# A change to a kernel

A Trainium2 kernel in Tile. Each change is traced through the code before it is run; then its result is given, and at the end why.

## The inputs

From the reference program:

~~~python
D_MODEL = 1024
BATCH = 1
SEQ = 512
DEPTH = 2
GRID_W = 64
CTX_LEN = 256
NORM_EPS = 1e-6
N_MOD = 6
POOL_WINDOWS = (2, 4, 8, 16)
POOL_GROUP = 64
POOL_WIDTH = POOL_GROUP * len(POOL_WINDOWS)
N_HEADS = 8
N_KV_HEADS = 2
HEAD_DIM = 64
Q_PER_KV = N_HEADS // N_KV_HEADS
ATTN_WIDTH = N_HEADS * HEAD_DIM
KV_WIDTH = N_KV_HEADS * HEAD_DIM
Q_BLOCK = 128
ROPE_THETA = 10000.0
HG_HEADS = 4
HG_DK = 64
HG_DV = 64
HG_WIDTH = HG_HEADS * HG_DK
HG_CHUNK = 16
D_FF = ((8 * D_MODEL + 3 * 256 - 1) // (3 * 256)) * 256
IN_SIZES = (POOL_WIDTH,
            ATTN_WIDTH, KV_WIDTH, KV_WIDTH,
            HG_WIDTH, HG_WIDTH,
            HG_WIDTH, HG_WIDTH,
            HG_WIDTH,
            D_MODEL, D_MODEL, D_MODEL)
IN_WIDTH = sum(IN_SIZES)
IN_SPLITS = tuple(int(s) for s in np.cumsum(IN_SIZES)[:-1])
kernel_name = "hybrid_pool_gqa_hgrn2_dit_trunk"
_drawn_inputs = setup_inputs
def setup_inputs(seed: int = 0) -> dict:
    key = jax.random.key(seed)
    ks = jax.random.split(key, 24)
    f32 = jnp.float32
    nrm = lambda k, shape, s: jax.random.normal(k, shape, f32) * s
    return {
        'x': nrm(ks[0], (BATCH, SEQ, D_MODEL), 1.0),
        'c': nrm(ks[1], (BATCH, D_MODEL), 1.0),
        'ctx': nrm(ks[2], (BATCH, CTX_LEN, D_MODEL), 1.0),
        'c_ctx': nrm(ks[3], (D_MODEL,), 1.0),
        'w_ada': nrm(ks[4], (DEPTH, D_MODEL, N_MOD * D_MODEL), 0.5 * D_MODEL ** -0.5),
        'b_ada': nrm(ks[5], (DEPTH, N_MOD * D_MODEL), 0.01),
        'norm1_w': 1.0 + nrm(ks[6], (DEPTH, D_MODEL), 0.02),
        'w_in': nrm(ks[7], (DEPTH, D_MODEL, IN_WIDTH), D_MODEL ** -0.5),
        'pool_w': nrm(ks[8], (DEPTH, len(POOL_WINDOWS), POOL_GROUP, POOL_GROUP), POOL_GROUP ** -0.5),
        'pool_scale': 1.0 + nrm(ks[9], (DEPTH, POOL_WIDTH), 0.1),
        'q_norm_w': 1.0 + nrm(ks[10], (DEPTH, HEAD_DIM), 0.02),
        'k_norm_w': 1.0 + nrm(ks[11], (DEPTH, HEAD_DIM), 0.02),
        'hg_lb_logits': nrm(ks[12], (DEPTH, 2, HG_WIDTH), 0.5),
        'hg_norm_w': 1.0 + nrm(ks[13], (DEPTH, HG_DV), 0.02),
        'w_branch_pool': nrm(ks[14], (DEPTH, POOL_WIDTH, D_MODEL), POOL_WIDTH ** -0.5),
        'w_branch_attn': nrm(ks[15], (DEPTH, ATTN_WIDTH, D_MODEL), ATTN_WIDTH ** -0.5),
        'w_branch_hg': nrm(ks[16], (DEPTH, HG_WIDTH, D_MODEL), HG_WIDTH ** -0.5),
        'w_out': nrm(ks[17], (DEPTH, D_MODEL, D_MODEL), D_MODEL ** -0.5),
        'norm2_w': 1.0 + nrm(ks[18], (DEPTH, D_MODEL), 0.02),
        'w_ffn_in': nrm(ks[19], (DEPTH, D_MODEL, 2 * D_FF), D_MODEL ** -0.5),
        'w_ffn_out': nrm(ks[20], (DEPTH, D_FF, D_MODEL), D_FF ** -0.5),
    }
def setup_inputs(seed=0):
    import zlib
    import numpy as np
    out = dict(_drawn_inputs(seed))
    spreads = {}
    factors = {'ctx': 5.298,
     'b_ada': 3.652,
     'norm1_w': 6.532,
     'pool_scale': 2.673,
     'q_norm_w': 8.0,
     'k_norm_w': 8.0,
     'hg_norm_w': 8.0,
     'norm2_w': 6.79}
    for name, (base, spread) in spreads.items():
        noise = np.random.default_rng([zlib.crc32(name.encode()), seed]).standard_normal(out[name].shape)
        drawn = base * np.exp(spread * noise) if base else spread * noise
        out[name] = jnp.asarray(drawn.astype(out[name].dtype))
    for name, factor in factors.items():
        out[name] = (out[name] * factor).astype(out[name].dtype)
    return out
~~~

## The kernel

This version passes the check below. Parts that the changes do not touch are left out, as marked.

~~~python
from collections import deque
from contextlib import ExitStack
from itertools import chain
import numpy as np
import concourse.bass as bass
import concourse.tile as tile
from concourse import mybir
from concourse._compat import with_exitstack
F32 = mybir.dt.float32
F32R = mybir.dt.float32r
U8 = mybir.dt.uint8
AF = mybir.ActivationFunctionType
ALU = mybir.AluOpType
AX = mybir.AxisListType
P = 128
D = 1024
KD = D // P
LC = 256
LX = 512
T = LC + LX
DEPTH = 2
EPS = 1e-6
NCH = T // P
DFF = 2816
NJ = DFF // P
JG = ((0, 8), (8, 7), (15, 7))
LEVELS = (1, 2, 4, 8, 16, 32, 64)
WINDOWS = (2, 4, 8, 16)
PADW = 800
PC0, PX0 = 8, 280
NB_ADA = 48
VECW = 48 + 8 + 8 + 2 + 1 + 1 + 1
O_B, O_N1, O_N2, O_PS, O_QN, O_KN, O_HN = 0, 48, 56, 64, 66, 67, 68
O_LB = DEPTH * VECW
PACE = {'hn': 3.5, 'gap': (6.4, 10.2), 'hg': (2.9, 2.6), 'att': (1.7, 1.5), 'head': (2.0, 0.6), 'last': (1.5, 1.2), 'tail': (7.0, 5.0)}
class Trunk:
    def __init__(self, ctx, tc, a):
        self.ctx, self.tc, self.nc, self.a = ctx, tc, tc.nc, a
        self.uid = 0
        self.fq = deque()
        self.side = deque()
        self.credit = 0.0
        self.ahead = 0
        self.pooled = []
        self.pend, self.after = iter(()), lambda: None
    def nm(self, s):
        self.uid += 1
        return f"{s}_{self.uid}"
    def t(self, pool, shape, dt, tag, bufs=None):
        kw = {} if bufs is None else {"bufs": bufs}
        return pool.tile(list(shape), dt, tag=tag, name=self.nm(tag), **kw)
    def pool(self, name, bufs=1, side=None):
        return self.tc.tile_pool(name=name, bufs=bufs, side=side)
    def queue(self, g):
        self.fq.append(g)
        return g
    def fill(self, us):
        self.side_step()
        self.credit += us
        while self.credit > 0 and self.fq:
            try:
                self.credit -= next(self.fq[0])
            except StopIteration:
                self.fq.popleft()
        self.credit = min(self.credit, 0.0)
    def side_step(self, all=False):
        while self.side:
            try:
                next(self.side[0])
                if not all:
                    return
            except StopIteration:
                self.side.popleft()
    def finish(self, g=None):
        while self.fq and (g is None or g in self.fq):
            for _ in self.fq[0]:
                pass
            self.fq.popleft()
        self.credit = 0.0
    @staticmethod
    def now(g):
        try:
            while True:
                next(g)
        except StopIteration as e:
            return e.value
    def setup(self):
        nc, tc, ctx = self.nc, self.tc, self.ctx
        self.cp = ctx.enter_context(self.pool("const"))
        self.hp = ctx.enter_context(self.pool("h"))
        self.wp = ctx.enter_context(self.pool("w", bufs=3))
        self.pa = ctx.enter_context(tc.tile_pool(name="pa", bufs=4, space=bass.MemoryType.PSUM))
        self.pgs = ctx.enter_context(ExitStack())
        self.pg = self.pgs.enter_context(tc.tile_pool(name="pg", bufs=2, space=bass.MemoryType.PSUM))
        self.wide = True
        self.dp = ctx.enter_context(tc.tile_pool(name="dr", bufs=1, space=bass.MemoryType.DRAM))
        cp = self.cp
        self.cact = self.t(cp, [P, KD, 32], F32, "cact")
        nc.sync.dma_start(out=self.cact, in_=self.a["cT"])
        nc.scalar.activation(self.cact, self.cact, AF.Silu)
        self.vec = self.t(cp, [P, DEPTH * VECW + 8], F32, "vec")
# ... lines 102 to 129 left out
        self.hnw = [self.t(cp, [P, 1], F32, f"hnw{l}") for l in range(DEPTH)]
        for l in range(DEPTH):
            nc.vector.tensor_scalar(out=self.hnw[l], in0=self.v(l, O_HN, 1), scalar1=0.5, scalar2=0.0, op0=ALU.mult, op1=ALU.add)
    def v(self, l, off, n):
        return self.vec[:, l * VECW + off:l * VECW + off + n]
    def ada_group(self, pool, l, fs, bufs, step):
        nc = self.nc
        n = 4 // len(fs)
        ps = self.t(self.pa, [P, P], F32, "att")
# ... lines 139 to 158 left out
        yield 0.2
    def mod_add(self, l, f0, n, src, nv):
        b = self.v(l, O_B, 48)[:, f0:f0 + n].unsqueeze(2).to_broadcast([P, n, nv])
        self.nc.vector.tensor_tensor(out=self.mod[l][:, f0:f0 + n, 0:nv], in0=src, in1=b, op=ALU.add)
    def mod_derive(self, l, f0, n, nv):
        i, d0 = f0 // 8, f0 % 8
        m = self.mod[l][:, f0:f0 + n, 0:nv]
        if i in (1, 4):
            w = self.v(l, O_N1 if i == 1 else O_N2, 8)[:, d0:d0 + n].unsqueeze(2).to_broadcast([P, n, nv])
            self.nc.vector.scalar_tensor_tensor(out=self.A[l][i // 4][:, d0:d0 + n, 0:nv], in0=m, scalar=1.0, in1=w, op0=ALU.add, op1=ALU.mult)
        if i == 2:
            self.nc.vector.tensor_scalar(out=self.g1h[l][:, d0:d0 + n, 0:nv], in0=m, scalar1=0.5, scalar2=0.0, op0=ALU.mult, op1=ALU.add)
    def ada_rows(self, pool, l):
# ... lines 172 to 176 left out
        for f in range(NB_ADA):
# ... lines 178 to 187 left out
            yield
    def with_ada(self, g):
        i = 0
        while True:
            try:
                yield next(g)
            except StopIteration as e:
                return e.value
            if i % 2 == 0:
                yield next(self.ada, 0.0)
            i += 1
    def load_w(self, src, shape, pool=None, tag=""):
        nc = self.nc
        pool = pool or self.wp
        with self.tc.high_priority(self.ahead):
            raw = self.t(self.wp, shape, F32, "raw", bufs=2)
            nc.sync.dma_start(out=raw, in_=src)
            hi = self.t(pool, shape, F32R, tag + "hi")
            nc.scalar.copy(hi, raw)
            lo = self.t(pool, shape, F32R, tag + "lo")
            nc.vector.tensor_sub(lo, raw, hi.bitcast(F32))
        return hi, lo
    def segs(self, full):
        return ((0, LC), (LC, T)) if full else ((LC, T),)
    def acc(self, segs):
        if self.wide:
            c0 = segs[0][0]
            return Acc([(c0, T, self.t(self.pg, [P, 1024], F32, "g")[:, 256 + c0:])])
        return Acc([(s0, s1, self.t(self.pg, [P, 512], F32, "g")[:, 0:s1 - s0]) for s0, s1 in segs])
    def mm3(self, ps, whi, wlo, xhi, xlo, segs, first, last):
        nc = self.nc
        for i, (w, x) in enumerate(((whi, xhi), (wlo, xhi), (whi, xlo))):
            for s0, s1 in segs:
                nc.tensor.matmul(ps.part(s0, s1), w, x[:, s0:s1], start=(first and i == 0), stop=(last and i == 2))
    def gemm_h(self, w, segs):
        hi, lo = w
        ps = self.acc(segs)
        for kk in range(KD):
            self.mm3(ps, hi[:, kk, :], lo[:, kk, :], self.h[0][kk], self.h[1][kk], segs, kk == 0, kk == KD - 1)
            yield 3 * sum(s1 - s0 for s0, s1 in segs) / 2370.0
        return ps
    def split(self, hi, lo, src):
        self.nc.scalar.copy(hi, src)
        self.nc.vector.tensor_sub(lo, src, hi.bitcast(F32))
    def rsqrt(self, out, ps, tmp, eng=None):
        nc = self.nc
        eng = eng or nc.vector
        nc.scalar.activation(out, ps, AF.Abs_reciprocal_sqrt, bias=self.eps)
        eng.scalar_tensor_tensor(out=tmp, in0=ps, scalar=EPS, in1=out, op0=ALU.add, op1=ALU.mult)
        eng.scalar_tensor_tensor(out=tmp, in0=tmp, scalar=-0.5, in1=out, op0=ALU.mult, op1=ALU.mult)
        eng.scalar_tensor_tensor(out=out, in0=tmp, scalar=1.5, in1=out, op0=ALU.add, op1=ALU.mult)
    def new_h(self):
        self.h = [[self.t(self.hp, [P, T], F32R, f"h{i}{d}") for d in range(KD)] for i in range(2)]
    def norm(self, x, A, B, g0, g1, pool, nb=4, order=range(KD)):
        nc = self.nc
        n = g1 - g0
        acc = self.t(pool, [P, n], F32, "nacc")
        for d in order:
            if d == order[0]:
                nc.scalar.activation(acc, x[d][:, g0:g1], AF.Square)
            else:
                sq = self.t(pool, [P, n], F32, "nsq", bufs=nb)
# ... lines 250 to 254 left out
        for s0, s1 in parts:
            ps = self.t(self.pa, [P, 512], F32, "att")
            o = slice(s0 - g0, s1 - g0)
            nc.tensor.matmul(ps[:, :s1 - s0], self.onesd, acc[:, o], start=True, stop=True)
            tmp = self.t(pool, [P, s1 - s0], F32, "nsq", bufs=nb)
            self.rsqrt(r[:, o], ps[:, :s1 - s0], tmp)
        yield
        hi, lo = self.h
        for d in range(KD):
            if d > 0 and d % 2 == 0:
                yield
            for s0, s1 in parts:
# ... lines 267 to 269 left out
                nc.scalar.activation(hi[d][:, s0:s1], tm, AF.Identity, bias=B[:, d, v:v + 1])
                if d % 2 == 0:
                    nc.vector.scalar_tensor_tensor(out=lo[d][:, s0:s1], in0=tm, scalar=B[:, d, v:v + 1], in1=hi[d][:, s0:s1].bitcast(F32), op0=ALU.add, op1=ALU.subtract)
                else:
                    nc.scalar.activation(tm, tm, AF.Identity, bias=B[:, d, v:v + 1])
                    nc.gpsimd.tensor_sub(lo[d][:, s0:s1], tm, hi[d][:, s0:s1].bitcast(F32))
    def headnorm(self, dst, src, c0, w, pool, tag, tagr):
        nc = self.nc
        sq = self.t(pool, [P, T], F32, tag, bufs=2 if tag == tagr else None)
        nc.scalar.activation(sq[:, c0:], src[:, c0:], AF.Square)
        self.fill(PACE['hn'])
        r = self.t(pool, [P, T], F32, tagr, bufs=2 if tag == tagr else None)
        for s0, s1 in self.segs(c0 == 0):
            ps = self.t(self.pa, [P, 512], F32, "att")
            n = s1 - s0
            nc.tensor.matmul(ps[:, :n], self.blk, sq[:, s0:s1], start=True, stop=True)
            self.rsqrt(r[:, s0:s1], ps[:, :n], sq[:, s0:s1])
        nc.vector.scalar_tensor_tensor(out=dst[:, c0:], in0=src[:, c0:], scalar=w, in1=r[:, c0:], op0=ALU.mult, op1=ALU.mult)
    def rope_lat(self, q, pool, tag):
        nc = self.nc
        sh = self.t(pool, [P, T], F32, tag, bufs=2)
        nc.vector.stream_shuffle(sh[:, LC:], q[:, LC:], [i ^ 16 for i in range(32)])
        nc.gpsimd.tensor_mul(sh[:, LC:], sh[:, LC:], self.rope[:, 1])
        nc.vector.tensor_mul(q[:, LC:], q[:, LC:], self.rope[:, 0])
        nc.vector.tensor_add(q[:, LC:], q[:, LC:], sh[:, LC:])
    def vproj(self, l, ws, side):
        nc = self.nc
        with self.pool("vw", side=side) as vp:
            hi = self.t(vp, [P, KD, 384], F32R, "vhi")
            lo = self.t(vp, [P, KD, 384], F32R, "vlo")
            for i in range(3):
                raw = self.t(self.wp, [P, KD, P], F32, "raw", bufs=2)
                with self.tc.high_priority(self.ahead):
                    nc.sync.dma_start(out=raw, in_=ws[i])
                    s = slice(i * P, i * P + P)
                    nc.scalar.copy(hi[:, :, s], raw)
                    nc.vector.tensor_sub(lo[:, :, s], raw, hi[:, :, s].bitcast(F32))
            for tt in (2, 3, 4, 5, 0, 1):
                ps = self.t(self.pa, [P, 512], F32, "att")
                c = slice(tt * P, tt * P + P)
                for kk in range(KD):
# ... lines 311 to 315 left out
                nc.scalar.copy(self.Vv[:, tt, :], ps[:, 256:384])
    def hgrn_proj(self, l, ws, full, hp, out):
        nc = self.nc
        c0 = 0 if full else LC
# ... lines 320 to 325 left out
        ps = yield from self.gemm_h(self.load_w(ws[2], [P, KD, P]), self.segs(full))
        q = self.t(hp, [P, T], F32, "hq")
        for s0, s1, a in ps:
            nc.scalar.copy(q[:, s0:s1], a)
        out.append(q)
    def hgrn(self, l, p, kkq, full, hp, bo):
        nc = self.nc
        c0 = 0 if full else LC
        ch0 = c0 // P
        F = PACE['hg'][l]
# ... lines 336 to 344 left out
        AT = self.t(hp, [P, 2, NCH, P], F32, "AT")
        def plain(X):
            return lambda ph, c: X[ph, c * P:(c + 1) * P]
        def pick(X, s0, n, h, ph=slice(0, P)):
            a = X[ph, 0, s0:s0 + n]
            return bass.AP(a.tensor, a.offset, [a.ap[0], (2 * h, n // (2 * h)), (T + h, 2), (1, h)])
# ... lines 351 to 365 left out
        K = self.t(hp, [P, T], F32, "K")
# ... lines 367 to 374 left out
        for li, h in enumerate(LEVELS):
# ... lines 376 to 378 left out
            def upd(X, e, s0, b):
                x = X[:, s0:].rearrange("p (n e h) -> p n e h", e=2, h=h)[:, :, e, :]
                n0 = s0 // (2 * h)
                nc.vector.tensor_tensor(out=x, in0=x, in1=b[:, n0:].unsqueeze(2).to_broadcast([P, nb - n0, h]), op=ALU.mult)
            def grow():
                upd(k[:, 0], 0, 0, two[:, 0, :, 1])
                upd(k[:, 1], 1, 0, two[:, 1, :, 0])
                upd(qq[:, 1], 1, c0, two[:, 0, :, 0])
                upd(qq[:, 0], 0, c0, two[:, 1, :, 1])
                nc.vector.tensor_mul(nxt, two[:, :, :, 0], two[:, :, :, 1])
            mk = self.masks[:, li, :].unsqueeze(1)
            K = self.t(hp, [P, T], F32, "K")
# ... lines 391 to 400 left out
        for dirn, src in ((0, k[:, 0]), (1, k[:, 1])):
# ... lines 402 to 408 left out
        for g in ((0, 2), (2, 4), (4, 5)):
            for dirn in range(2):
# ... lines 411 to 414 left out
                for i in range(*g):
                    c, nx = order[i], order[i + 1]
                    for hd in range(2):
# ... lines 418 to 420 left out
                        else:
                            nc.vector.scalar_tensor_tensor(out=st[ph, dirn, nx, ph], in0=st[ph, dirn, c, ph], scalar=dec[ph, dirn, c:c + 1], in1=pt[ph, i - g[0], ph], op0=ALU.mult, op1=ALU.add)
            self.fill(1.5)
        o = self.t(hp, [P, T], F32, "K")
        for g0 in range(ch0, NCH, 4):
            g = range(g0, min(g0 + 4, NCH))
            pt = self.t(self.pa, [P, 4, P], F32, "att")
            for i, c in enumerate(g):
                sl = slice(c * P, (c + 1) * P)
                nc.tensor.matmul(pt[:, i, :], st[:, 0, c, :], qq[:, 1, sl], start=True, stop=False)
                nc.tensor.matmul(pt[:, i, :], st[:, 1, c, :], qq[:, 0, sl], start=False, stop=False)
                for hd in range(2):
                    nc.tensor.matmul(pt[64 * hd:64 * hd + 64, i, :], self.Vt[:, c, p * P + 64 * hd:p * P + 64 * hd + 64], AT[:, hd, c, :], start=False, stop=True)
            n = len(g)
            nc.scalar.copy(o[:, g0 * P:(g0 + n) * P], pt[:, :n].rearrange("p c t -> p (c t)"))
        on = self.t(hp, [P, T], F32, "K")
        self.headnorm(on, o, c0, self.hnw[l], hp, "Q", "f")
        nc.vector.tensor_mul(on[:, c0:], on[:, c0:], self.hg_gate[p][:, c0:])
        self.split(bo[0][p][:, c0:], bo[1][p][:, c0:], on[:, c0:])
    def poolmix(self, l, t, w, full, pool):
        nc = self.nc
        ps = yield from self.gemm_h(self.load_w(w, [P, KD, P]), self.segs(full))
        u = self.t(pool, [P, PADW], F32, "pu", bufs=2)
        a2 = self.t(pool, [P, PADW], F32, "pa")
        a4 = self.t(pool, [P, PADW], F32, "pb")
        b = 0 if full else PX0 - 16
        n = PADW
        nc.gpsimd.memset(u[:, b:], 0.0)
        segs = (((0, LC), PC0), ((LC, T), PX0)) if full else (((LC, T), PX0),)
        for (s0, s1), o in segs:
            nc.scalar.copy(u[:, o:o + s1 - s0], ps.part(s0, s1))
        self.side.append(self.windows(t, u, a2, a4, b, full, segs, pool))
        sc = self.v(l, O_PS, 2)[:, t:t + 1]
        self.pooled.append((t, u, sc, segs))
    def windows(self, t, u, a2, a4, b, full, segs, pool):
# ... lines 456 to 474 left out
        for ph, s in halves:
            for (s0, s1), o in segs:
# ... lines 477 to 480 left out
                yield
    def poolout(self, t, bo):
        nc = self.nc
        t, u, sc, segs = self.pooled.pop(0)
        self.side_step(True)
        yield 1.3
        for (s0, s1), o in segs:
            m = s1 - s0
            pt = self.t(self.pa, [P, 512], F32, "att")
            nc.tensor.matmul(pt[:, :m], self.poolw[:, t, :], u[:, o:o + m], start=True, stop=True)
            nc.scalar.activation(bo[0][t][:, s0:s1], pt[:, :m], AF.Copy, scale=sc)
            nc.vector.scalar_tensor_tensor(out=bo[1][t][:, s0:s1], in0=pt[:, :m], scalar=sc, in1=bo[0][t][:, s0:s1].bitcast(F32), op0=ALU.mult, op1=ALU.subtract)
    def attn_setup(self, ap):
        nc = self.nc
        self.qs2 = [[self.t(ap, [P, T], F32R, f"qs2{i}{o}") for o in range(2)] for i in range(2)]
        self.kl = [[self.t(ap, [P, T], F32R, f"kl{kv}{o}") for o in range(2)] for kv in range(2)]
        for o in range(2):
            pl = slice(64 - 64 * o, 128 - 64 * o)
            for i in range(2):
                nc.gpsimd.memset(self.kl[i][o][pl, :].bitcast(F32), 1.0)
                nc.gpsimd.memset(self.qs2[i][o][pl, :].bitcast(F32), 0.0)
        self.m2 = self.t(ap, [P, 2, 32], F32, "m2")
        nc.gpsimd.memset(self.m2, 0.0)
        self.kv = [None, None]
    def attn_kv(self, kv, k, ap):
        nc = self.nc
        ko = slice(64 * kv, 64 * kv + 64)
        khh = self.t(ap, [P, T], F32R, f"khh{kv}")
        for o in (kv, 1 - kv):
            nc.scalar.copy(khh[64 * o:64 * o + 64, :], k[ko, :])
        for o in (kv, 1 - kv):
            nc.vector.tensor_sub(self.kl[kv][o][64 * o:64 * o + 64, :], k[ko, :], khh[ko, :].bitcast(F32))
        self.kv[kv] = khh
    def attn_max(self, p, q, full, ap):
        nc = self.nc
        c0 = 0 if full else LC
# ... lines 517 to 527 left out
        self.head = (s, mx)
# ... lines 529 to 551 left out
    def attn_rows(self, p, full):
        nc = self.nc
        c0 = 0 if full else LC
        q0 = c0 // P
        n, nr = NCH - q0, 2 * NCH
        pt = self.t(self.pa, [P, P], F32, "att")
        nc.tensor.transpose(pt[:64, :], self.m2.rearrange("p a b -> p (a b)"), self.ident)
        for o in range(2):
            b, r = 64 - 64 * o, 32 * o
            nc.vector.tensor_tensor(out=self.qs2[p % 2][o][b:b + nr, c0:].rearrange("p (a b) -> p a b", b=P), in0=pt[r:r + nr].unsqueeze(1).to_broadcast([nr, n, P]), in1=self.mneg[r:r + nr, q0:].unsqueeze(2).to_broadcast([nr, n, P]), op=ALU.mult)
        return self.head[0]
    def attn_pv(self, p, s, full, ap, oun, sm, hooks):
        nc = self.nc
        kv = p // 2
        khh, kl, s2 = self.kv[kv], self.kl[kv], self.qs2[p % 2]
        vs = slice(64 * kv, 64 * kv + 64)
        jobs = [(LC, T, (sk,)) for sk in range(NCH)]
        if full:
            jobs.append((0, LC, (0, 1)))
        es, pvs = {}, {}
        tot = self.t(ap, [P, 2, LX], F32, "tot")
        def score(i):
            s0, s1, sks = jobs[i]
            n = s1 - s0
            e = es[i] = self.t(ap, [P, 2, 512], F32, "e", bufs=3)
            for o in range(2):
                pst = self.t(self.pa, [P, 512], F32, "att")
                for u, sk in enumerate(sks):
                    kc = slice(sk * P, (sk + 1) * P)
                    nc.tensor.matmul(pst[:, u * n:(u + 1) * n], khh[:, kc], s[o][:, s0:s1], start=True, stop=False)
                    nc.tensor.matmul(pst[:, u * n:(u + 1) * n], kl[o][:, kc], s2[o][:, s0:s1], start=False, stop=True)
                nc.scalar.activation(e[:, o, :], pst, AF.Exp, scale=0.125)
            if s0 > 0 and i > 0:
                nc.vector.tensor_add(tot, es[0] if i == 1 else tot, e)
        def pair(out, w, i, n, start, stop):
            for u, sk in enumerate(jobs[i][2]):
                for o in range(2):
                    nc.tensor.matmul(out[64 * o:64 * o + 64, :n], w(sk), es[i][:, o, u * n:(u + 1) * n], start=(start and u == 0), stop=(stop and u == len(jobs[i][2]) - 1))
        def value(i):
            s0, s1, sks = jobs[i]
            n = s1 - s0
            if s0 not in pvs:
                pvs[s0] = self.t(self.pa, [P, 512], F32, "att")
            pv = pvs[s0]
            last = sks[-1] == (1 if s0 == 0 else NCH - 1)
            pair(pv, lambda sk: self.Vv[:, sk, vs], i, n, sks[0] == 0, last)
            if last:
                nc.scalar.copy(oun.get()[:, s0:s1], pv[:, :n])
            if s0 == 0:
                ps = self.t(self.pa, [P, 512], F32, "att")
                pair(ps, lambda sk: self.onesd[:, 0:64], i, n, True, True)
                nc.scalar.copy(sm.get()[:, s0:s1], ps[:, :n])
        score(0)
        hooks(0)
        score(1)
        for i in range(len(jobs)):
            hooks(i + 1)
            value(i)
            if i + 2 < len(jobs):
                score(i + 2)
        return tot
    def attention(self, l, k, qproj, full, ap, bo):
        c0 = 0 if full else LC
        F, FH, FL = PACE['att'][l], PACE['head'][l], PACE['last'][l]
        q = self.now(qproj(0))
        self.attn_kv(0, k, ap)
        self.fill(6.0)
        nxt = self.attn_max(0, q, full, ap)
        next(nxt)
        q = self.now(qproj(1))
        for _ in nxt:
            self.fill(0.6)
        self.fill(3.0)
        s = self.attn_rows(0, full)
        self.fill(3.0)
        late = iter(())
        for p in range(4):
            nxt = self.attn_max(p + 1, q, full, ap) if p < 3 else None
            hi, lo = bo[0][p], bo[1][p]
            oun = Lazy(lambda: self.t(ap, [P, T], F32, "ntmp", bufs=2))
            state = {}
            def hooks(i):
                if i > 0:
                    next(late, None)
                if i == 5:
                    self.now(late)
                if nxt is not None:
                    if i < 4:
                        next(nxt, None)
                        next(nxt, None)
                    elif i == 4:
                        for _ in nxt:
                            pass
                    elif i == 5:
                        state["s"] = self.attn_rows(p + 1, full)
                if i == 5 and p < 2:
                    state["q"] = self.now(qproj(p + 2))
                if i == 3 and p == 0:
                    self.attn_kv(1, k, ap)
                self.fill(F if nxt is not None else FL)
            sm = Lazy(lambda: self.t(ap, [P, T], F32, "sm"))
            tot = self.attn_pv(p, s, full, ap, oun, sm, hooks)
            late = self.attn_out(c0, oun.get(), tot, sm.get(), hi, lo)
            if p == 3:
                self.now(late)
            self.fill(FH)
            s, q = state.get("s"), state.get("q")
    def attn_out(self, c0, oun, tot, sm, hi, lo):
        nc = self.nc
        ps = self.t(self.pa, [P, 512], F32, "att")
        for o in range(2):
            nc.tensor.matmul(ps[64 * o:64 * o + 64, :], self.onesd[:, 0:64], tot[:, o, :], start=True, stop=True)
        nc.scalar.copy(sm[:, LC:], ps)
        yield
        for s0 in range(c0, T, 128):
            nc.vector.reciprocal(sm[:, s0:s0 + 128], sm[:, s0:s0 + 128])
            if c0 > 0 or s0 % 256 > 0:
                yield
        nc.vector.scalar_tensor_tensor(out=oun[:, c0:], in0=oun[:, c0:], scalar=1.0 / D, in1=sm[:, c0:], op0=ALU.mult, op1=ALU.mult)
        self.split(hi[:, c0:], lo[:, c0:], oun[:, c0:])
    def gate(self, w, full, pool):
        c0 = 0 if full else LC
        ps = yield from self.gemm_h(w, self.segs(full))
        t = self.t(pool, [P, T], F32, "tanh", bufs=2)
        for s0, s1, a in ps:
            self.nc.scalar.activation(t[:, s0:s1], a, AF.Tanh, scale=0.5)
        return t
    def branch(self, w, col, nk, bo, full):
        ps = self.acc(self.segs(full))
        hi, lo = w
        for kk in range(nk):
            self.mm3(ps, hi[:, kk, col:col + P], lo[:, kk, col:col + P], bo[0][kk], bo[1][kk], self.segs(full), kk == 0, kk == nk - 1)
            yield 3 * sum(s1 - s0 for s0, s1 in self.segs(full)) / 2370.0
        return ps
    def early_gates(self, ws, full, pool, ready):
        c0 = 0 if full else LC
        for d in range(KD):
            if ready.stop:
                return
            g = self.gate(self.load_w(ws[d], [P, KD, P]), full, pool)
            th = yield from g
            self.nc.sync.dma_start(out=ready.dr[d][:, c0:], in_=th[:, c0:])
            ready.n = d + 1
    def merge(self, ws, wsrc, nk, bo, full, pool, done, prev=None, ready=None):
        nc = self.nc
        c0 = 0 if full else LC
        per = 8 // nk
        wb = th = None
        for d in range(KD + 1):
            nth = None
            if d < KD and ready is not None and d < ready.n:
                nth = self.t(pool, [P, T], F32, "tanh", bufs=2)
                nc.sync.dma_start(out=nth[:, c0:], in_=ready.dr[d][:, c0:])
            elif d < KD:
                g = self.gate(self.load_w(ws[d], [P, KD, P]), full, pool)
                nth = yield from (g if d == 0 else self.with_ada(g))
            if d > 0:
                e = d - 1
                if e % per == 0:
                    wb = self.load_w(wsrc[e // per], [P, nk, P * per])
                y = self.t(pool, [P, T], F32, "ybuf", bufs=1 if ready is None else 2)
                if prev is not None:
                    nc.sync.dma_start(out=y[:, c0:], in_=prev[e][:, c0:])
                ps = yield from self.with_ada(self.branch(wb, (e % per) * P, nk, bo, full))
                t = y if prev is None else th
                for s0, s1, a in ps:
                    nc.vector.scalar_tensor_tensor(out=t[:, s0:s1], in0=th[:, s0:s1], scalar=1.0, in1=a, op0=ALU.add, op1=ALU.mult)
                if prev is not None:
                    nc.gpsimd.tensor_add(y[:, c0:], y[:, c0:], th[:, c0:])
                done(e, y)
            th = nth
    def layer(self, l, full, pre):
        nc, tc = self.nc, self.tc
        near, far = ("left", "right") if full else ("right", "left")
        c0 = 0 if full else LC
        segs = self.segs(full)
        W = self.a["w_in"][l]
        with tc.manual_schedule(engines={mybir.EngineType.SP}) if full else ExitStack():
            gates = pre([W[p] for p in range(2)])
        mp = tc.tile_pool(name=f"mp{l}", bufs=1, side=near)
# ... lines 732 to 735 left out
        hgp = tc.tile_pool(name=f"hg{l}", bufs=1, side=near)
        hg = hgp.__enter__()
        self.poolw = self.t(hg, [P, 2, P], F32, "poolw")
        nc.gpsimd.dma_start(out=self.poolw, in_=self.a["pool_w"][l])
        self.hg_gate = [self.t(hg, [P, T], F32, f"hgate{p}") for p in range(2)]
        for t, ps in zip(self.hg_gate, gates):
# ... lines 742 to 755 left out
        hwp = QP(hws.enter_context(tc.tile_pool(name=f"hw{l}", bufs=1, side=near)))
        kkq = [[], []]
        self.now(self.hgrn_proj(l, [W[i] for i in (5, 6, 7)], full, hwp, kkq[0]))
# ... lines 759 to 761 left out
        mgp = tc.tile_pool(name=f"mg{l}", bufs=1, side=far)
# ... lines 763 to 771 left out
        def spill(i):
            return lambda d, y: nc.sync.dma_start(out=ydr[i][d][:, c0:], in_=y[:, c0:])
        self.ada = iter(())
        def swap():
            pps.close()
            if full:
                ap = pps.enter_context(self.pool("ada1", side=far))
                self.ada = chain.from_iterable(self.ada_group(ap, 0, (f,), 7, KD // 2) for f in range(16, 48, 4))
            yield 0.0
# ... lines 781 to 785 left out
        self.finish()
        assert next(self.ada, None) is None
        pps.close()
        hws.close()
        hgp.__exit__(None, None, None)
        bap = tc.tile_pool(name=f"ba{l}", bufs=1, side=near)
        bae = bap.__enter__()
        bo_a = [[self.t(bae, [P, T], F32R, f"boa{i}{t}") for t in range(4)] for i in range(2)]
        atp = tc.tile_pool(name=f"at{l}", bufs=1, side=near)
        at = atp.__enter__()
        self.attn_setup(at)
        self.queue(self.merge([W[26 + d] for d in range(KD)], self.a["w_bh"][l], 2, bo_h, full, mge, spill(1), ydr[0]))
        ready = Ready([self.t(self.dp, [P, T], F32, f"tdr{d}") for d in range(KD)])
        self.queue(self.early_gates([W[34 + d] for d in range(KD)], full, mge, ready))
        k = self.t(at, [P, T], F32, "sm")
        ps = self.now(self.gemm_h(self.load_w(W[21], [P, KD, P]), self.segs(True)))
        for s0, s1, a in ps:
            nc.scalar.copy(k[:, s0:s1], a)
        self.headnorm(k, k, 0, self.v(l, O_KN, 1), at, "ntmp", "ntmp")
        self.rope_lat(k, at, "ntmp")
        def qproj(i):
            q = self.t(at, [P, T], F32, "q")
            ps = yield from self.gemm_h(self.load_w(W[22 + i], [P, KD, P]), segs)
            for s0, s1, a in ps:
                nc.scalar.copy(q[:, s0:s1], a)
            self.headnorm(q, q, c0, self.v(l, O_QN, 1), at, "ntmp", "ntmp")
            self.rope_lat(q, at, "ntmp")
            return q
        self.attention(l, k, qproj, full, at, bo_a)
        self.fill(PACE['tail'][l])
        ready.stop = True
        self.finish()
        atp.__exit__(None, None, None)
        mgp.__exit__(None, None, None)
        yp = tc.tile_pool(name=f"y{l}", bufs=1, side=far)
        ype = yp.__enter__()
        yh = [[self.t(ype, [P, T], F32R, f"y{i}{d}") for d in range(KD)] for i in range(2)]
        adp = ExitStack()
        ymp = adp.enter_context(self.pool(f"ym{l}", side=far))
        for c in self.merge([W[34 + d] for d in range(KD)], self.a["w_ba"][l], 4, bo_a, full, ymp,
                            lambda d, y: self.split(yh[0][d][:, c0:], yh[1][d][:, c0:], y[:, c0:]), ydr[1], ready):
            pass
        adp.close()
        bap.__exit__(None, None, None)
        mp.__exit__(None, None, None)
        xpool = tc.tile_pool(name=f"xr{l}", bufs=1, side=near)
# ... lines 832 to 836 left out
        npool = tc.tile_pool(name=f"n{l}", bufs=1, side=near)
# ... lines 838 to 841 left out
        with self.pool(f"u{l}", side=far) as up:
            adap = ExitStack()
            ada = iter(())
            for g, (j0, nj) in enumerate(JG):
# ... lines 846 to 879 left out
                else:
                    for d in range(KD):
# ... lines 882 to 885 left out
                        for s0, s1 in segs:
                            self.resid(x[d], self.mod[l][:, 40:48, :], d, ps.part(s0, s1), s0, s1)
                        if not full and g == len(JG) - 1:
                            nc.sync.dma_start(out=self.a["out"][:, d], in_=x[d][:, LC:])
        return x, xpool, norms, npool
    def gemm_part(self, ws, outs, tg, half=False):
        nc = self.nc
        wo = list(zip(ws, outs))
        order = [(kk, x) for kk in range(KD) for x in wo]
        if half:
            order = order[:len(order) // 2]
            for i in range(0, len(wo), 2):
                order += [(kk, x) for kk in range(KD // 2, KD) for x in wo[i:i + 2]]
        for kk, ((hi, lo), o) in order:
            if True:
                for i, (w, x) in enumerate(((hi, 0), (lo, 0), (hi, 1))):
                    nc.tensor.matmul(o, w[:, kk, :], self.h[x][kk][:, tg[0]:tg[1]], start=(kk == 0 and i == 0), stop=(kk == KD - 1 and i == 2))
    def first_tiles(self, ws, groups, norms, segs):
        accs = []
        for i in range(len(ws)):
            if i < 2 or not self.wide:
                accs.append(self.acc(segs))
            else:
                accs.append(Acc([(s0, s1, self.t(self.pa, [P, 512], F32, "att")[:, 0:s1 - s0]) for s0, s1 in segs]))
        def outs(i, tg):
            return accs[i].part(*tg)
        n = len(ws)
        self.gemm_part(ws[:2], [outs(i, groups[0]) for i in range(2)], groups[0])
        next(norms)
        self.gemm_part(ws[2:], [outs(i, groups[0]) for i in range(2, n)], groups[0])
        for _ in norms:
            pass
        self.gemm_part(ws, [outs(i, groups[1]) for i in range(n)], groups[1], True)
        return accs
    def grouped(self, groups, wload, nk, src, x, g, A, B, pool, side):
        norms = []
        ws = {}
        keep = 4 if nk == KD else 3
        kept = [d for d in range(KD) if not 2 <= d < 2 + keep][-3:] + list(range(2, 2 + keep))
        with self.pool(self.nm("wc"), side=side) as wc:
# ... lines 926 to 950 left out
    def resid(self, x, g, d, ps, s0, s1):
        v = 1 if s0 == 0 else 0
        self.nc.vector.scalar_tensor_tensor(out=x[:, s0:s1], in0=ps, scalar=g[:, d, v:v + 1], in1=x[:, s0:s1], op0=ALU.mult, op1=ALU.add)
    def run(self):
        nc, tc = self.nc, self.tc
        with tc.manual_schedule(engines={mybir.EngineType.PE}):
            self.body()
    def body(self):
# ... lines 959 to 961 left out
        def start(wsrc):
            def half(n):
                for _ in range(n):
                    for g in gs:
                        next(g)
            with ExitStack() as st:
# ... lines 968 to 977 left out
                for i in range(4):
                    ag = self.ada_group(ap, 0, (2 * i, KD + 2 * i), 12, KD)
                    next(ag)
                    if i > 0:
                        half(2)
                    self.now(ag)
                    if i == 0:
                        gs = [self.gemm_h(self.load_w(w, [P, KD, P]), self.segs(True)) for w in wsrc]
                    next(n, None)
                half(1)
                return [self.now(g) for g in gs]
        x, xpool, n, npool = self.layer(0, True, start)
        xdr = [self.t(self.dp, [P, T], F32, f"xdr{d}") for d in range(KD)]
        for d in range(KD):
            nc.sync.dma_start(out=xdr[d][:, LC:], in_=x[d][:, LC:])
        self.xsrc = xdr
        def second(wsrc):
            self.pgs.close()
            self.pg = self.pgs.enter_context(tc.tile_pool(name="pg1", bufs=4, space=bass.MemoryType.PSUM))
            self.wide = False
            ps = [self.acc(self.segs(False)) for _ in wsrc]
            self.gemm_part([self.load_w(w, [P, KD, P]) for w in wsrc], [p.part(LC, T) for p in ps], (LC, T))
            self.pend = n
            self.after = lambda: (npool.__exit__(None, None, None), xpool.__exit__(None, None, None))
            return ps
        _, xpool1, _, npool1 = self.layer(1, False, second)
        npool1.__exit__(None, None, None)
        xpool1.__exit__(None, None, None)
class Acc:
    def __init__(self, parts):
        self.parts = parts
    def __iter__(self):
        return iter(self.parts)
    def part(self, s0, s1):
        for p0, p1, ap in self.parts:
            if p0 <= s0 and s1 <= p1:
                return ap[:, s0 - p0:s1 - p0]
class Ready:
    def __init__(self, dr):
        self.dr, self.n, self.stop = dr, 0, False
class Lazy:
    def __init__(self, make):
        self.make, self.tile = make, None
    def get(self):
        if self.tile is None:
            self.tile = self.make()
        return self.tile
class QP:
    BUFS = {"K": 2}
    def __init__(self, pool):
        self.pool = pool
    def tile(self, shape, dt, tag=None, name=None, bufs=None):
        return self.pool.tile(shape, dt, tag=tag, name=name, bufs=bufs or self.BUFS.get(tag, 1))
@with_exitstack
def kernel_body(ctx: ExitStack, tc: tile.TileContext, aps: dict):
    Trunk(ctx, tc, aps).run()
GRID_W = 64
IN_SIZES = (256, 512, 128, 128, 256, 256, 256, 256, 256, 1024, 1024, 1024)
def _in_order():
    off = np.concatenate([[0], np.cumsum(IN_SIZES)]) // P
    pool, q, k, v, hq, hi, zf, zb, hgate, gp, ga, gh = (int(o) for o in off[:-1])
    o = [hgate, hgate + 1, hi, hi + 1, v, zf, zb, hq, pool, pool + 1, zf + 1, zb + 1, hq + 1]
    o += [gp + d for d in range(8)] + [k] + [q + i for i in range(4)]
    o += [gh + d for d in range(8)] + [ga + d for d in range(8)]
    return o
def _tiles(w, kk, width):
    L, K, N = w.shape
    return np.ascontiguousarray(w.reshape(L, kk, P, N // width, width).transpose(0, 3, 2, 1, 4))
def _feat(v):
    L, N = v.shape
    return v.reshape(L, N // P, P).transpose(2, 0, 1)
# ... lines 1049 to 1081 left out
def _pack(x, c, ctx, c_ctx, w_ada, b_ada, norm1_w, w_in, pool_w, pool_scale, q_norm_w, k_norm_w, hg_lb_logits,
          hg_norm_w, w_branch_pool, w_branch_attn, w_branch_hg, w_out, norm2_w, w_ffn_in, w_ffn_out):
    f = np.float32
    A = {}
# ... lines 1086 to 1116 left out
def kernel(**inputs):
# ... lines 1118 to 1122 left out
    for name, a in packed.items():
        arrays[f"in_{name}_dram"] = a
        aps[name] = nc.dram_tensor(f"in_{name}_dram", a.shape, mybir.dt.from_np(a.dtype), kind="ExternalInput").ap()
    aps["out"] = nc.dram_tensor("out_0_dram", (P, KD, LX), F32, kind="ExternalOutput").ap()
# ... lines 1127 to 1132 left out
~~~

## The check

Each version is built for the chip and then run in the instruction-level simulator with its race detector on. The run must end, and the outputs must be finite and agree with the reference within bounds. A version can fail by a data race, a semaphore race, a deadlock, NaN or inf, wrong values, a read of memory that it has not written, or a refusal by the build. The simulator fills memory that was never written with NaN and refuses most reads of bytes that still belong to an earlier tile. Tile gives a tile its slot at its first write; tiles of one tag take their slots in the order in which the code first writes them, while other ready work may be reordered; a deadlock over slots is found when the kernel is built.

## Change 1, to the kernel above

~~~diff
--- before.py
+++ after.py
@@ -32,7 +32,7 @@
 VECW = 48 + 8 + 8 + 2 + 1 + 1 + 1
 O_B, O_N1, O_N2, O_PS, O_QN, O_KN, O_HN = 0, 48, 56, 64, 66, 67, 68
 O_LB = DEPTH * VECW
-PACE = {'hn': 3.5, 'gap': (6.4, 10.2), 'hg': (2.9, 2.6), 'att': (1.7, 1.5), 'head': (2.0, 0.6), 'last': (1.5, 1.2), 'tail': (7.0, 5.0)}
+PACE = {'hn': 3.5, 'gap': (6.4, 10.2), 'hg': (2.9, 2.6), 'att': (2.4, 2.2), 'head': (1.5, 1.0), 'last': (1.0, 0.8), 'tail': (7.0, 5.0)}
 class Trunk:
     def __init__(self, ctx, tc, a):
         self.ctx, self.tc, self.nc, self.a = ctx, tc, tc.nc, a
@@ -91,8 +91,7 @@
         self.wp = ctx.enter_context(self.pool("w", bufs=3))
         self.pa = ctx.enter_context(tc.tile_pool(name="pa", bufs=4, space=bass.MemoryType.PSUM))
         self.pgs = ctx.enter_context(ExitStack())
-        self.pg = self.pgs.enter_context(tc.tile_pool(name="pg", bufs=2, space=bass.MemoryType.PSUM))
-        self.wide = True
+        self.banks(True)
         self.dp = ctx.enter_context(tc.tile_pool(name="dr", bufs=1, space=bass.MemoryType.DRAM))
         cp = self.cp
         self.cact = self.t(cp, [P, KD, 32], F32, "cact")
@@ -207,6 +206,12 @@
             lo = self.t(pool, shape, F32R, tag + "lo")
             nc.vector.tensor_sub(lo, raw, hi.bitcast(F32))
         return hi, lo
+    def banks(self, wide):
+        self.pgs.close()
+        self.pg = self.pgs.enter_context(self.tc.tile_pool(name=self.nm("pg"), bufs=2 if wide else 3, space=bass.MemoryType.PSUM))
+        if not wide:
+            self.pv = self.pgs.enter_context(self.tc.tile_pool(name=self.nm("pv"), bufs=1, space=bass.MemoryType.PSUM))
+        self.wide = wide
     def segs(self, full):
         return ((0, LC), (LC, T)) if full else ((LC, T),)
     def acc(self, segs):
@@ -219,13 +224,18 @@
         for i, (w, x) in enumerate(((whi, xhi), (wlo, xhi), (whi, xlo))):
             for s0, s1 in segs:
                 nc.tensor.matmul(ps.part(s0, s1), w, x[:, s0:s1], start=(first and i == 0), stop=(last and i == 2))
-    def gemm_h(self, w, segs):
-        hi, lo = w
-        ps = self.acc(segs)
-        for kk in range(KD):
-            self.mm3(ps, hi[:, kk, :], lo[:, kk, :], self.h[0][kk], self.h[1][kk], segs, kk == 0, kk == KD - 1)
-            yield 3 * sum(s1 - s0 for s0, s1 in segs) / 2370.0
+    def product(self, w, xs, nk, segs, take=None):
+        ps = None
+        for part in (segs,) if self.wide or take is None else [(x,) for x in segs]:
+            ps = self.acc(part)
+            for kk in range(nk):
+                self.mm3(ps, w[0][kk], w[1][kk], xs[0][kk], xs[1][kk], part, kk == 0, kk == nk - 1)
+                yield 3 * sum(s1 - s0 for s0, s1 in part) / 2370.0
+            for x in ps if take is not None else ():
+                take(*x)
         return ps
+    def gemm_h(self, w, segs, take=None):
+        return self.product([[x[:, kk, :] for kk in range(KD)] for x in w], self.h, KD, segs, take)
     def split(self, hi, lo, src):
         self.nc.scalar.copy(hi, src)
         self.nc.vector.tensor_sub(lo, src, hi.bitcast(F32))
@@ -273,21 +283,21 @@
                 else:
                     nc.scalar.activation(tm, tm, AF.Identity, bias=B[:, d, v:v + 1])
                     nc.gpsimd.tensor_sub(lo[d][:, s0:s1], tm, hi[d][:, s0:s1].bitcast(F32))
-    def headnorm(self, dst, src, c0, w, pool, tag, tagr):
-        nc = self.nc
-        sq = self.t(pool, [P, T], F32, tag, bufs=2 if tag == tagr else None)
+    def headnorm(self, dst, src, c0, w, scratch):
+        nc = self.nc
+        sq = scratch(0)
         nc.scalar.activation(sq[:, c0:], src[:, c0:], AF.Square)
         self.fill(PACE['hn'])
-        r = self.t(pool, [P, T], F32, tagr, bufs=2 if tag == tagr else None)
+        r = scratch(1)
         for s0, s1 in self.segs(c0 == 0):
             ps = self.t(self.pa, [P, 512], F32, "att")
             n = s1 - s0
             nc.tensor.matmul(ps[:, :n], self.blk, sq[:, s0:s1], start=True, stop=True)
             self.rsqrt(r[:, s0:s1], ps[:, :n], sq[:, s0:s1])
         nc.vector.scalar_tensor_tensor(out=dst[:, c0:], in0=src[:, c0:], scalar=w, in1=r[:, c0:], op0=ALU.mult, op1=ALU.mult)
-    def rope_lat(self, q, pool, tag):
-        nc = self.nc
-        sh = self.t(pool, [P, T], F32, tag, bufs=2)
+    def rope_lat(self, q, scratch):
+        nc = self.nc
+        sh = scratch(0)
         nc.vector.stream_shuffle(sh[:, LC:], q[:, LC:], [i ^ 16 for i in range(32)])
         nc.gpsimd.tensor_mul(sh[:, LC:], sh[:, LC:], self.rope[:, 1])
         nc.vector.tensor_mul(q[:, LC:], q[:, LC:], self.rope[:, 0])
@@ -434,7 +444,7 @@
             n = len(g)
             nc.scalar.copy(o[:, g0 * P:(g0 + n) * P], pt[:, :n].rearrange("p c t -> p (c t)"))
         on = self.t(hp, [P, T], F32, "K")
-        self.headnorm(on, o, c0, self.hnw[l], hp, "Q", "f")
+        self.headnorm(on, o, c0, self.hnw[l], lambda i: self.t(hp, [P, T], F32, "Qf"[i]))
         nc.vector.tensor_mul(on[:, c0:], on[:, c0:], self.hg_gate[p][:, c0:])
         self.split(bo[0][p][:, c0:], bo[1][p][:, c0:], on[:, c0:])
     def poolmix(self, l, t, w, full, pool):
@@ -591,7 +601,7 @@
             s0, s1, sks = jobs[i]
             n = s1 - s0
             if s0 not in pvs:
-                pvs[s0] = self.t(self.pa, [P, 512], F32, "att")
+                pvs[s0] = self.t(self.pv, [P, 512], F32, "pv")
             pv = pvs[s0]
             last = sks[-1] == (1 if s0 == 0 else NCH - 1)
             pair(pv, lambda sk: self.Vv[:, sk, vs], i, n, sks[0] == 0, last)
@@ -602,11 +612,13 @@
                 pair(ps, lambda sk: self.onesd[:, 0:64], i, n, True, True)
                 nc.scalar.copy(sm.get()[:, s0:s1], ps[:, :n])
         score(0)
-        hooks(0)
+        hooks(0, 0)
+        hooks(0, 1)
         score(1)
         for i in range(len(jobs)):
-            hooks(i + 1)
+            hooks(i + 1, 0)
             value(i)
+            hooks(i + 1, 1)
             if i + 2 < len(jobs):
                 score(i + 2)
         return tot
@@ -630,25 +642,24 @@
             hi, lo = bo[0][p], bo[1][p]
             oun = Lazy(lambda: self.t(ap, [P, T], F32, "ntmp", bufs=2))
             state = {}
-            def hooks(i):
-                if i > 0:
+            def hooks(i, half):
+                if i > 0 and half == 0:
                     next(late, None)
-                if i == 5:
+                if (i, half) == (5, 0):
                     self.now(late)
                 if nxt is not None:
-                    if i < 4:
+                    if (i, half) < (4, 1) and i + half != 1 or (i, half) == (1, 0):
                         next(nxt, None)
-                        next(nxt, None)
-                    elif i == 4:
+                    elif (i, half) == (4, 1):
                         for _ in nxt:
                             pass
-                    elif i == 5:
+                    elif (i, half) == (5, 0):
                         state["s"] = self.attn_rows(p + 1, full)
-                if i == 5 and p < 2:
+                if (i, half) == (5, 1) and p < 2:
                     state["q"] = self.now(qproj(p + 2))
-                if i == 3 and p == 0:
+                if (i, half) == (3, 1) and p == 0:
                     self.attn_kv(1, k, ap)
-                self.fill(F if nxt is not None else FL)
+                self.fill(0.5 * (F if nxt is not None else FL))
             sm = Lazy(lambda: self.t(ap, [P, T], F32, "sm"))
             tot = self.attn_pv(p, s, full, ap, oun, sm, hooks)
             late = self.attn_out(c0, oun.get(), tot, sm.get(), hi, lo)
@@ -671,18 +682,13 @@
         self.split(hi[:, c0:], lo[:, c0:], oun[:, c0:])
     def gate(self, w, full, pool):
         c0 = 0 if full else LC
-        ps = yield from self.gemm_h(w, self.segs(full))
-        t = self.t(pool, [P, T], F32, "tanh", bufs=2)
-        for s0, s1, a in ps:
-            self.nc.scalar.activation(t[:, s0:s1], a, AF.Tanh, scale=0.5)
-        return t
-    def branch(self, w, col, nk, bo, full):
-        ps = self.acc(self.segs(full))
-        hi, lo = w
-        for kk in range(nk):
-            self.mm3(ps, hi[:, kk, col:col + P], lo[:, kk, col:col + P], bo[0][kk], bo[1][kk], self.segs(full), kk == 0, kk == nk - 1)
-            yield 3 * sum(s1 - s0 for s0, s1 in self.segs(full)) / 2370.0
-        return ps
+        t = Lazy(lambda: self.t(pool, [P, T], F32, "tanh", bufs=2))
+        def take(s0, s1, a):
+            self.nc.scalar.activation(t.get()[:, s0:s1], a, AF.Tanh, scale=0.5)
+        yield from self.gemm_h(w, self.segs(full), take)
+        return t.get()
+    def branch(self, w, col, nk, bo, full, take):
+        return self.product([[x[:, kk, col:col + P] for kk in range(nk)] for x in w], bo, nk, self.segs(full), take)
     def early_gates(self, ws, full, pool, ready):
         c0 = 0 if full else LC
         for d in range(KD):
@@ -712,10 +718,10 @@
                 y = self.t(pool, [P, T], F32, "ybuf", bufs=1 if ready is None else 2)
                 if prev is not None:
                     nc.sync.dma_start(out=y[:, c0:], in_=prev[e][:, c0:])
-                ps = yield from self.with_ada(self.branch(wb, (e % per) * P, nk, bo, full))
                 t = y if prev is None else th
-                for s0, s1, a in ps:
+                def take(s0, s1, a):
                     nc.vector.scalar_tensor_tensor(out=t[:, s0:s1], in0=th[:, s0:s1], scalar=1.0, in1=a, op0=ALU.add, op1=ALU.mult)
+                yield from self.with_ada(self.branch(wb, (e % per) * P, nk, bo, full, take))
                 if prev is not None:
                     nc.gpsimd.tensor_add(y[:, c0:], y[:, c0:], th[:, c0:])
                 done(e, y)
@@ -793,28 +799,32 @@
         bo_a = [[self.t(bae, [P, T], F32R, f"boa{i}{t}") for t in range(4)] for i in range(2)]
         atp = tc.tile_pool(name=f"at{l}", bufs=1, side=near)
         at = atp.__enter__()
+        self.banks(False)
         self.attn_setup(at)
         self.queue(self.merge([W[26 + d] for d in range(KD)], self.a["w_bh"][l], 2, bo_h, full, mge, spill(1), ydr[0]))
         ready = Ready([self.t(self.dp, [P, T], F32, f"tdr{d}") for d in range(KD)])
         self.queue(self.early_gates([W[34 + d] for d in range(KD)], full, mge, ready))
         k = self.t(at, [P, T], F32, "sm")
-        ps = self.now(self.gemm_h(self.load_w(W[21], [P, KD, P]), self.segs(True)))
-        for s0, s1, a in ps:
-            nc.scalar.copy(k[:, s0:s1], a)
-        self.headnorm(k, k, 0, self.v(l, O_KN, 1), at, "ntmp", "ntmp")
-        self.rope_lat(k, at, "ntmp")
+        self.now(self.gemm_h(self.load_w(W[21], [P, KD, P]), self.segs(True), lambda s0, s1, a: nc.scalar.copy(k[:, s0:s1], a)))
+        def early(i):
+            return self.t(at, [P, 2, 512], F32, "e", bufs=3).rearrange("p a b -> p (a b)")[:, 0:T]
+        def later(i):
+            return self.t(at, [P, T], F32, "ntmp", bufs=2)
+        self.headnorm(k, k, 0, self.v(l, O_KN, 1), early)
+        self.rope_lat(k, later)
         def qproj(i):
+            scratch = early if i == 0 else later
             q = self.t(at, [P, T], F32, "q")
-            ps = yield from self.gemm_h(self.load_w(W[22 + i], [P, KD, P]), segs)
-            for s0, s1, a in ps:
-                nc.scalar.copy(q[:, s0:s1], a)
-            self.headnorm(q, q, c0, self.v(l, O_QN, 1), at, "ntmp", "ntmp")
-            self.rope_lat(q, at, "ntmp")
+            yield from self.gemm_h(self.load_w(W[22 + i], [P, KD, P]), segs, lambda s0, s1, a: nc.scalar.copy(q[:, s0:s1], a))
+            self.headnorm(q, q, c0, self.v(l, O_QN, 1), scratch)
+            self.rope_lat(q, scratch)
             return q
         self.attention(l, k, qproj, full, at, bo_a)
         self.fill(PACE['tail'][l])
         ready.stop = True
         self.finish()
+        if full:
+            self.banks(True)
         atp.__exit__(None, None, None)
         mgp.__exit__(None, None, None)
         yp = tc.tile_pool(name=f"y{l}", bufs=1, side=far)
@@ -992,9 +1002,7 @@
             nc.sync.dma_start(out=xdr[d][:, LC:], in_=x[d][:, LC:])
         self.xsrc = xdr
         def second(wsrc):
-            self.pgs.close()
-            self.pg = self.pgs.enter_context(tc.tile_pool(name="pg1", bufs=4, space=bass.MemoryType.PSUM))
-            self.wide = False
+            self.banks(False)
             ps = [self.acc(self.segs(False)) for _ in wsrc]
             self.gemm_part([self.load_w(w, [P, KD, P]) for w in wsrc], [p.part(LC, T) for p in ps], (LC, T))
             self.pend = n
~~~

### Trace

1. The diff, hunk by hunk.
   - `PACE`: three host-side pacing pairs change.
   - `setup`/`banks`: the `pg` pool is built by `banks(wide)`. Wide gives 2 slots; otherwise 3 slots plus a one-slot `pv` pool. Both are PSUM.
   - `product`/`gemm_h`/`branch`: one generator, with an optional `take` that evacuates each segment.
   - `headnorm`/`rope_lat`: scratch comes from a function. Tags are `Q`/`f`, `e` or `ntmp`.
   - `attn_pv`: the value accumulator moves from tag `att` to `pv`; `hooks` takes a half.
   - `attention`: the hook schedule is divided in two.
   - `gate`/`merge`: evacuation moves into `take`.
   - `layer`: `banks(False)` before attention and `banks(True)` after it in layer 0; k and the first q use `e` scratch.
   - `second`: `banks(False)` replaces four `pg` slots.

2. Does PSUM fit? `pa` has 4 banks. Wide `pg` is 2 × [P, 1024] fp32 = 2 × 4 KiB, which is 4 banks. Narrow is 3 + 1 = 4 banks. The Trainium skill's PSUM page gives 8 banks of 2 KiB, so both fill exactly 8. `self.pgs.close()` empties the stack (`pv`, then `pg`) before new pools enter; in `setup` the stack is empty. Names come from `nm`, and `uid` exists by then. Space closes.

3. Does a pool switch strand a live accumulator? `banks(False)` in `layer` stands after `self.finish()`, and the merge and early gates are queued after it. `banks(True)` follows `ready.stop = True` and `self.finish()`. Both queues are drained at the switches, and later tiles on those banks carry Tile dependencies.

4. `product` in layer 0 narrow mode. `segs` is ((0,256),(256,768)). With `take`, the loop makes `[((0,256),), ((256,768),)]`; `acc` makes one [P,512] tile sliced to 256, eight `kk` steps run with `start` at kk=0,i=0 and `stop` at kk=7,i=2, and `take(0,256,a)` evacuates it. The second pass uses 512 columns, one bank. `part(s0,s1)` matches in both. In wide mode one part (0,768) is taken whole. A call without `take` (`hgrn_proj`, `poolmix`) happens in wide mode, or in layer 1 with one segment or, for the `self.segs(True)` calls of `hgrn_proj`, two. Operand lists `x[:, kk, :]` and `x[:, kk, col:col + P]` reproduce the old slices.

5. Late binding of `take` in `merge`: `t` and `th` are set before `yield from`, and `th = nth` comes after it, so the closure reads this trip's tiles. In `gate`, the Lazy tile is written over both segments before `t.get()` is returned. In `merge` with `prev`, `t` is `th`, and the y add follows both takes. Closed.

6. Slots of `g` in attention. The queue's head generator may hold one open accumulator, and `qproj` holds one while `self.now` drains it: two of three. No third holder appears in printed attention code.

7. The single `pv` slot. Layer 0 jobs are sk 0..5 on (256,768), then (0,256). `value(0)` first writes pv; `value(5)` stops it and copies to `oun`; only `value(6)` writes the second pv tile, which is copied before the next head pair. The copy needs an `ntmp` slot. `qproj(p+2)` runs at (5,1), before `value(5)`, and its scratch readers are issued by then; the old `oun` ends in `self.now(late)` at (5,0). No cycle. Each half `64*o` is its own column tile in disjoint quadrants, so each `start` clears only its own bits per the skill's zero-region rule.

8. Hook counts. `next(nxt)` fires at (0,0), (1,0), (1,1), (2,0), (2,1), (3,0), (3,1), (4,0): eight, as before (2 × 4). (4,1) exhausts it, (5,0) calls `attn_rows`, and (5,1) overwrites `q` after its readers. `attn_kv(1, k, ap)` at (3,1) of p=0 precedes `sm.get()`, which reuses k's slot, and precedes p=1, where the maxima of p=2 need `kv[1]`. `late` advances at (1..4,0) and finishes at (5,0). The new `tot` is first written in `score(1)` on VectorE and waits for the matmul at hook (1,0); that matmul does not depend on the new `tot`. Closed.

9. Scratch on `e`. The view is `[P,2,512]` flattened and cut to 768 columns, within 1024. k takes two, q0 takes three, over three slots; each `sq` and `r` is finished before a later owner needs its slot. `sq[:, c0:]` is written by Square before the matmul reads `sq[:, s0:s1]`. A score writes all 1024 elements of its own `e` tile: 512 per o in every job, since the last has 2 × 256. No unwritten read. The memory class and engines are as for `ntmp`.

10. Layer 1 now runs with three `g` slots instead of four. `second` opens two accumulators (`range(2)`), fine. `first_tiles` is different: `if i < 2 or not self.wide: accs.append(self.acc(segs))` opens `len(ws)` of them, all held until `gemm_part(ws, ..., groups[1], True)`. With three weights, slots 0, 1, 2 suffice. With four, the fourth's first matmul would stand before the finish of the first three on the PE, whose order is manual: a deadlock.

11. What fixes `len(ws)`? The call is in left-out lines. `wp` has `bufs=3` for `hi` and `lo`, so weights from the default pool held together number at most three; that supports three. The pairs `wo[i:i + 2]`, and the exact room in wide mode (4 banks of `g`, up to 4 of `att` for two more tiles of two segments), would suit four. The printed lines do not settle it, so the question stays open as the main risk.

12. Weighing. Every printed path closes: banks sum to 8, evacuations precede slot reuse, and the split hooks retain their order. The riskiest access is the fourth-or-fewer `g` accumulator in `first_tiles` for layer 1, bounded only by `bufs=3` of the weight pool. The forecast is a pass, with a slot deadlock at build as the alternative.

Verdict before the run: it passes the check (chance of passing: 58 in 100).

### Result

The version deadlocked.

~~~text
DeadlockException: Deadlock detected!
Tile hi_2356_14803 (needed by I-14804, InstTensorCopy from kernel.py::205) is waiting for a slot of tag 'hi' of pool 'w' (bufs=3); all of that tag's slots are held by hi_2323_14524, hi_2326_14530, hi_2329_14536.
Tile g_2337_14549 (needed by I-14609, InstMatmult from kernel.py::912) is waiting for a slot of tag 'g' of pool 'pg_1845' (bufs=3); all of that tag's slots are held by g_2334_14546, g_2335_14547, g_2336_14548.
Tile raw_2366_14870 (needed by I-14871, InstDMACopy from kernel.py::203) is waiting for a slot of tag 'raw' of pool 'w' (bufs=2); all of that tag's slots are held by raw_2355_14801, raw_2358_14807.
If the tiles on a line above must be live at the same time, raise bufs= for their tag or give some of them another tag.
  line 1135, in kernel: with tile.TileContext(nc) as tc:
~~~

## Trying a fix

Step 10 found it: `first_tiles` opens four accumulators in layer 1, so g_2337 waits for g_2334 to g_2336, the three slots of `pg_1845`. The waits on `hi` and `raw` are likely its consequence. After attention the idle `pv` bank must return to `g`.

~~~diff
--- before.py
+++ after.py
@@ -207,8 +207,8 @@
             nc.vector.tensor_sub(lo, raw, hi.bitcast(F32))
         return hi, lo
-    def banks(self, wide):
+    def banks(self, wide, pv=True):
         self.pgs.close()
-        self.pg = self.pgs.enter_context(self.tc.tile_pool(name=self.nm("pg"), bufs=2 if wide else 3, space=bass.MemoryType.PSUM))
-        if not wide:
+        self.pg = self.pgs.enter_context(self.tc.tile_pool(name=self.nm("pg"), bufs=2 if wide else 3 if pv else 4, space=bass.MemoryType.PSUM))
+        if pv and not wide:
             self.pv = self.pgs.enter_context(self.tc.tile_pool(name=self.nm("pv"), bufs=1, space=bass.MemoryType.PSUM))
         self.wide = wide
@@ -824,6 +824,5 @@
         ready.stop = True
         self.finish()
-        if full:
-            self.banks(True)
+        self.banks(full, False)
         atp.__exit__(None, None, None)
         mgp.__exit__(None, None, None)
~~~

After attention layer 1 again has four `g` slots and no `pv` pool, as before the change, so all four accumulators can stay open; PSUM is 4 + 4 = 8 banks. Layer 0 still gets its two wide slots. The extra pool switch follows `self.finish()`, as in layer 0. What remains is a race or wrong value in the new attention order, which the build fault may have hidden; a pass is likelier. Chance of passing: 82 in 100.

The patched version passed the check.

The run confirms that the build no longer deadlocks and that the check passes; the patched version was not run on a chip. The patch cures the fault: layer 1 gets its fourth `g` bank after attention. It gives up only the three-plus-`pv` split there. "must return to `g`" is too strong: the `else` branch of `first_tiles` already shows `att` as another place for the fourth accumulator.

## Why change 1 failed

The rule, from the code: accumulators held open together under a fixed PE order may not exceed the slots of their tag. In `first_tiles` nothing frees one before `gemm_part(ws, ..., groups[1], True)`, whose first half, `order[:len(order) // 2]`, touches every accumulator before the pairs finish any. Before the change `name="pg1", bufs=4` in `second` protected these lines. The call of `first_tiles` is in left-out lines; the fourth accumulator is read from the message, where g_2337 waits for a matmul of `gemm_part` while g_2334 to g_2336 hold the slots.

On a chip. The build stops while the instructions are being ordered, so no program exists and nothing reaches a chip.

The trace in hindsight. Step 10 found the fault exactly. Step 11 then left `len(ws)` open, and step 12 forecast a pass. Step 11 took "`wp` has `bufs=3`" as support for three weights, assuming that all come from the default pool. But `grouped` opens its own pool, `with self.pool(self.nm("wc"), side=side) as wc`, and `load_w` accepts a `pool`, so `wp` need not bound the count.

The printed lines leaned towards four: the pairing `wo[i:i + 2]`, and above all the replaced pool of `bufs=4` under `not self.wide`, where each accumulator took `g`. A pool cut from four to three with its consumer unchanged was the thing to weigh. The patched version gives that consumer four slots again and passes.

Step 12's "Every printed path closes" contradicted steps 10 and 11, which had left the path through `first_tiles` open. Its "bounded only by `bufs=3` of the weight pool" repeats the wrong bound.

To carry over. When a change shrinks a PSUM pool, count the accumulators each unchanged consumer holds open under the fixed PE order, and take the old `bufs` as evidence of that count before leaning on the bound of some other pool.
